# A change to a kernel

A Trainium2 kernel in raw Bass. Each change is traced through the code before it is run; then its result is given, and at the end why.

## The inputs

From the reference program:

~~~python
D_MODEL = 1024
BATCH = 1
SEQ = 2048
DEPTH = 1
DEC_BATCH = 8
DEC_SEQ = 8
PAST_LEN = 8192
PAGE_SIZE = 128
HEAD_DIM = 64
H_A = 8
Q_LORA = 384
KV_LORA = 256
QK_NOPE = 64
QK_ROPE = 32
V_HEAD = 64
H_B = 4
DILATED_PATTERNS = ((128, 1), (512, 4), (2048, 16))
WIN_MAX = 2048
ROT_DIM = HEAD_DIM // 4
H_C = 4
N_MEM = 256
MIX_A = H_A * V_HEAD
MIX_B = H_B * HEAD_DIM
MIX_C = H_C * HEAD_DIM
MIX_WIDTH = MIX_A + MIX_B + MIX_C
ROPE_THETA = 500000.0
EPS = 1e-6
Q_BLOCK = 128
ATT_SCALE = HEAD_DIM ** -0.5
MLA_SCALE = (QK_NOPE + QK_ROPE) ** -0.5
PROJ_SIZES = (Q_LORA, KV_LORA, QK_ROPE, MIX_B, MIX_B, MIX_B, MIX_C, MIX_WIDTH)
D_PROJ = sum(PROJ_SIZES)
SPLIT_POINTS = tuple(int(c) for c in np.cumsum(PROJ_SIZES)[:-1])
kernel_name = 'hymba_mla_dilated_memxattn_decode_step'
_drawn_inputs = setup_inputs
def setup_inputs(seed: int = 0) -> dict:
    key = jax.random.key(seed)
    ks = jax.random.split(key, 21)
    n_pages = PAST_LEN // PAGE_SIZE
    n_used = DEC_BATCH * n_pages
    n_pool = n_used + n_used // 4
    buf_len = min(WIN_MAX, PAST_LEN)
    def normal(k, shape, scale=1.0):
        return jax.random.normal(k, shape, jnp.float32) * scale
    def gain(k, n):
        return 1.0 + normal(k, (DEPTH, n), 0.01)
    page_table = jax.random.permutation(ks[5], n_pool)[:n_used].reshape(DEC_BATCH, n_pages).astype(jnp.int32)
    return {
        'x_prompt': normal(ks[0], (BATCH, SEQ, D_MODEL)),
        'x_sample': normal(ks[1], (DEC_BATCH, DEC_SEQ, D_MODEL)),
        'mem_prompt': normal(ks[2], (BATCH, N_MEM, D_MODEL)),
        'cache_ckv': normal(ks[3], (DEPTH, n_pool, PAGE_SIZE, KV_LORA)),
        'cache_krope': normal(ks[4], (DEPTH, n_pool, PAGE_SIZE, QK_ROPE)),
        'page_table': page_table,
        'cache_win_k': normal(ks[6], (DEPTH, DEC_BATCH, buf_len, H_B, HEAD_DIM)),
        'cache_win_v': normal(ks[7], (DEPTH, DEC_BATCH, buf_len, H_B, HEAD_DIM)),
        'cache_mem_k': normal(ks[8], (DEPTH, DEC_BATCH, N_MEM, H_C, HEAD_DIM)),
        'cache_mem_v': normal(ks[9], (DEPTH, DEC_BATCH, N_MEM, H_C, HEAD_DIM)),
        'norm_in': gain(ks[10], D_MODEL),
        'w_in': normal(ks[11], (DEPTH, D_MODEL, D_PROJ), D_MODEL ** -0.5),
        'q_a_norm': gain(ks[12], Q_LORA),
        'w_uq': normal(ks[13], (DEPTH, Q_LORA, H_A, QK_NOPE + QK_ROPE), Q_LORA ** -0.5),
        'kv_a_norm': gain(ks[14], KV_LORA),
        'w_uk': normal(ks[15], (DEPTH, KV_LORA, H_A, QK_NOPE), KV_LORA ** -0.5),
        'w_uv': normal(ks[16], (DEPTH, KV_LORA, H_A, V_HEAD), KV_LORA ** -0.5),
        'mem_norm': gain(ks[17], D_MODEL),
        'w_mem_kv': normal(ks[18], (DEPTH, D_MODEL, 2 * MIX_C), D_MODEL ** -0.5),
        'w_out': normal(ks[19], (DEPTH, MIX_WIDTH, D_MODEL), MIX_WIDTH ** -0.5),
        'norm_final': 1.0 + normal(ks[20], (D_MODEL,), 0.01),
    }
def setup_inputs(seed=0):
    import zlib
    import numpy as np
    out = dict(_drawn_inputs(seed))
    spreads = {}
    factors = {'cache_ckv': 7.248,
     'cache_krope': 8.0,
     'norm_in': 5.728,
     'q_a_norm': 8.0,
     'kv_a_norm': 5.792,
     'mem_norm': 5.769,
     'norm_final': 5.872}
    for name, (base, spread) in spreads.items():
        noise = np.random.default_rng([zlib.crc32(name.encode()), seed]).standard_normal(out[name].shape)
        drawn = base * np.exp(spread * noise) if base else spread * noise
        out[name] = jnp.asarray(drawn.astype(out[name].dtype))
    for name, factor in factors.items():
        out[name] = (out[name] * factor).astype(out[name].dtype)
    return out
~~~

## The kernel

This version passes the check below. Parts that the changes do not touch are left out, as marked.

~~~python
from contextlib import ExitStack
import numpy as np
import concourse.bass as bass
from concourse import mybir
F32 = mybir.dt.float32
F32R = mybir.dt.float32r
I32 = mybir.dt.int32
ALU = mybir.AluOpType
ACT = mybir.ActivationFunctionType
AXX = mybir.AxisListType.X
P = 128
D = 1024
DK = D // P
SEQ = 2048
NT_PROMPT = SEQ // P
DEC_B, DEC_T = 8, 8
# ... lines 17 to 19 left out
H_A, NOPE, ROPE, VH = 8, 64, 32, 64
QL, KVL = 384, 256
# ... lines 22 to 25 left out
PAGE, N_PAGES, PAST = 128, 64, 8192
# ... lines 27 to 40 left out
    def sb(self, name, shape, dt=F32):
        return self.stack.enter_context(self.nc.sbuf_tensor(f"{self.prefix}_{name}", shape, dt, side=self.side))
    def ps(self, name, shape):
        return self.stack.enter_context(self.nc.psum_tensor(f"{self.prefix}_{name}", shape, F32))
    def sem(self, name):
        self.sems.append(self.nc.alloc_semaphore(f"{self.prefix}_{name}"))
        return self.sems[-1]
# ... lines 48 to 56 left out
def input_projection(nc, io, in_rms, mkT, mv):
    RAW = 3
    with ExitStack() as stack:
# ... lines 60 to 70 left out
        rows = b.sb("rows", [P, 2, D])
# ... lines 72 to 76 left out
        ckv = b.sb("ckv", [P, 2, KVL])
        kr_in = b.sb("kr_in", [P, 2, ROPE])
        kr = b.sb("kr", [P, 2, ROPE])
# ... lines 80 to 99 left out
        w_high, w_low, consts = b.sem("w_high"), b.sem("w_low"), b.sem("consts")
# ... lines 101 to 112 left out
        def _(sp):
            sp.dma_start(gain[:], io["in_gain"]).then_inc(consts, 16)
            sp.dma_start(ident[:], io["ident"]).then_inc(consts, 16)
            sp.dma_start(kv_gain[:], io["kv_gain"].rearrange("(o n) -> o n", o=1).broadcast_to([P, KVL])).then_inc(consts, 16)
            sp.dma_start(q_gain[:], io["q_gain"].rearrange("(o n) -> o n", o=1).broadcast_to([P, QL])).then_inc(consts, 16)
            def load(n, k, u):
                sp.wait_ge(x_low, n + 1)
                sp.wait_ge(rope_done, n + 1)
                sp.dma_start(x_raw[:, u, :, :], io["xT"].rearrange("(k p) t -> p k t", p=P)[:, :, bass.ds(n * P, P)]).then_inc(x_loaded[u], 16)
                sp.dma_start(rot[:, u, :], io["rot"][bass.ds(n * P, P), :]).then_inc(x_loaded[u], 16)
                sp.wait_ge(rows_used, n + 1)
                sp.dma_start(rows[:, u, :], io["x"][bass.ds(n * P, P), :]).then_inc(rows_loaded[u], 16)
# ... lines 125 to 129 left out
            def store(n, u):
                sp.wait_ge(rope_done, n + 3)
                sp.wait_ge(act_evac, NC * n + 2 * NC)
                t = bass.ds(n * P, P)
                sp.dma_start(io["ckv_out"][t, :], ckv[:, u, :]).then_inc(stored, 16)
                sp.dma_start(io["kr_out"][t, :], kr[:, u, :]).then_inc(stored, 16)
# ... lines 136 to 158 left out
        def _(pool):
            def store(n, u):
                t = bass.ds(n * P, P)
# ... lines 162 to 177 left out
        def _(act):
            act.sem_inc(rows_used, 2)
            act.sem_inc(act_evac, NC)
            act.wait_ge(consts, 64)
# ... lines 182 to 229 left out
        def _(dve):
# ... lines 231 to 237 left out
            def tile(n, u, last=False):
                links = [0]
                def link(ins):
                    links[0] += 1
                    ins.then_inc(chain, 1)
                    dve.wait_ge(chain, n * CHAIN + links[0])
                dve.wait_ge(stats_done, n + 1)
                link(dve.tensor_scalar(v[:, u, 0:1], ss[:, u, 0:1], 1.0 / D, EPS, ALU.mult, ALU.add))
# ... lines 246 to 248 left out
                dve.tensor_scalar(v[:, u, 1:3], v[:, u, 1:3], EPS, None, ALU.add).then_inc(v_done, 1)
# ... lines 250 to 254 left out
                dve.tensor_copy(in_rms[:, bass.ds(n, 1)], r[:, u, 0:1]).then_inc(r_done, 1)
                dve.wait_ge(staging_free, n + 1)
                dve.scalar_tensor_tensor(cq[:, u, :], acc[:, 0, 0:QL], r[:, u, 1:2], q_gain[:], ALU.mult, ALU.mult).then_inc(dve_evac, 1)
                dve.scalar_tensor_tensor(ckv[:, u, :], acc[:, 1, 0:KVL], r[:, u, 2:3], kv_gain[:], ALU.mult, ALU.mult).then_inc(dve_evac, 1)
# ... lines 259 to 264 left out
                dve.tensor_tensor(kr[:, u, 0:16], rt[:, 0, :], rt[:, 1, :], ALU.subtract)
                link(dve.tensor_tensor(kr[:, u, 16:32], rt[:, 2, :], rt[:, 3, :], ALU.add))
                dve.wait_ge(act_evac, n * NC + NC + 3)
                c8 = rot[:, u:u + 1, 32:40].broadcast_to([P, 2 * H_B, 8])
                s8 = rot[:, u:u + 1, 40:48].broadcast_to([P, 2 * H_B, 8])
# ... lines 270 to 274 left out
                dve.tensor_tensor(y2, bt[:, 2, :, :], bt[:, 3, :, :], ALU.add).then_inc(rope_done, 1)
# ... lines 276 to 298 left out
            dve.tensor_scalar(mem_v[:], mem_ss[:], 1.0 / D, EPS, ALU.mult, ALU.add).then_inc(mem_mean, 1)
# ... lines 300 to 305 left out
        def _(pe):
# ... lines 307 to 318 left out
            def transposes(n, u):
# ... lines 320 to 322 left out
                groups = [[cq[:, u, 0:P], cq[:, u, P:2 * P], cq[:, u, 2 * P:], ckv[:, u, 0:P]],
                          [ckv[:, u, P:], qc[:, u, 0:P], qc[:, u, P:], kr[:, u, :]],
# ... lines 325 to 361 left out
def prompt_windows_and_memory(nc, io, mkT, mv):
    REC = 256 + 2 * H_B
    NBUF = 4
    with ExitStack() as stack:
# ... lines 366 to 420 left out
        def strided(buf, seg, w, i, q, back, n):
            if seg == "d16":
                return buf[:, :, :].rearrange("p h (m r) -> p h r m", r=16)[:, :, bass.ds(w, 1), :].rearrange("p h o m -> p h (o m)")
            if seg == "d4":
                lo = (q - back) * P
                return buf[:, :, :].rearrange("p h (m r) -> p h r m", r=4)[:, :, bass.ds(i, 1), lo:lo + n].rearrange("p h o m -> p h (o m)")
            return buf[:, :, bass.ds((w - back) * P, n)]
        def token_rows(dram, seg, w, i, q):
            if seg == "d16":
                return dram[0:SEQ, :].rearrange("(m r) c -> r m c", r=16)[bass.ds(w, 1), :, :].rearrange("o m c -> (o m) c")
            if seg == "d4":
                return dram[0:SEQ, :].rearrange("(m r) c -> r m c", r=4)[bass.ds(i, 1), q * P:(q + 1) * P, :].rearrange("o m c -> (o m) c")
            return dram[bass.ds(w * P, P), :]
        @block.sync
        def _(sp):
# ... lines 436 to 440 left out
            def slot(w, i, q, s, seg, stages, first):
                if seg == "d4" and first and q == 0:
                    sp.dma_start(xT[:], blocks(FB_QC)).then_inc(x_loaded, 16)
                if 0 in stages and seg != "mem":
# ... lines 445 to 447 left out
                    for j in range(n):
# ... lines 449 to 451 left out
                        elif seg == "d1":
                            rows = io["wv_out"][bass.ds((w - (n - 1 - j)) * P, P), :]
# ... lines 454 to 460 left out
                if 3 in stages:
# ... lines 462 to 468 left out
                    else:
                        c0 = MIX_A if seg == "d1" else MIX_A + 256
                        sp.dma_start(io["mix"][bass.ds(v * P, P), c0:c0 + 256], out[:, u, :]).then_inc(stored[u], 16)
# ... lines 472 to 476 left out
        def _(pool):
            pool.memset(zeros[:], 0.0).then_inc(zeroed, 1)
            pool.wait_ge(loaded, 64)
            def add_patterns(v, qv, s):
# ... lines 481 to 483 left out
                for g in (1, 2):
                    pool.tensor_tensor(weighted[:, u, g, :].rearrange("p (h d) -> p h d", d=HD), rec[:, qv, g, 0:256].rearrange("p (h d) -> p h d", d=HD),
                                       part[:, qv, g, :].rearrange("p (h o) -> p h o", o=1).broadcast_to([P, H_B, HD]), ALU.mult).then_inc(patterns_weighted, 1)
                pool.wait_ge(patterns_weighted, 2 * v + 2)
                pool.tensor_tensor(added[:, u, :], weighted[:, u, 1, :], weighted[:, u, 2, :], ALU.add).then_inc(pair_added, 1)
# ... lines 489 to 506 left out
        def _(pe):
            pe.wait_ge(loaded, 64)
            def slot(w, i, q, s, seg, stages, first):
                base = s * NT_PROMPT
                if 0 in stages:
                    n, u = blocks_of(seg, q, first), q % 2
                    pe.wait_ge(staged, 2 * base + w * 2 + 2)
                    if not (s == 0 and first and q < 2):
                        pe.wait_ge(masked, base + w - 1)
# ... lines 516 to 520 left out
                if 2 in stages:
                    v, qv = w - 2, (q - 2) % NBUF
                    n, u = blocks_of(seg, qv, first and q >= 2), qv % 2
                    pe.wait_ge(turned_act, base + v + 1)
                    pe.wait_ge(turned_dve, base + v + 1)
                    if seg != "mem":
                        pe.wait_ge(v_loaded[qv], (s * NBUF + (i if q >= 2 else i - 1) + 1) * 32)
                    if not (s == 0 and first and q < 3):
                        pe.wait_ge(out_kept, base + v)
# ... lines 530 to 535 left out
                if 1 in stages:
                    v, qv = w - 1, (q - 1) % NBUF
                    n, u = blocks_of(seg, qv, first and q >= 1), qv % 2
                    pe.wait_ge(exp_done, base + v + 1)
                    if not (s == 0 and first and q < 2):
                        pe.wait_ge(turned_act, base + v)
                        pe.wait_ge(turned_dve, base + v)
                    pe.sem_inc(ready_to_turn, 1)
                    for h in range(H_B):
                        for j in range(2 - n, 2):
                            for lane in range(2):
                                rows = slice(HD * lane, HD * lane + HD)
                                mm = pe.transpose(turned[:, lane, h, j, :], probs[rows, u, h, j * P:(j + 1) * P], ident[rows, rows])
                    mm.then_inc(turned_done, 1)
                if 2 in stages:
                    v, qv = w - 2, (q - 2) % NBUF
                    pe.wait_ge(out_kept, base + v + 1)
                    if not (s == 0 and first and q < 3):
                        pe.wait_ge(result_done, base + v)
# ... lines 555 to 559 left out
        def _(act):
            def slot(w, i, q, s, seg, stages, first):
                base = s * NT_PROMPT
                if 2 in stages:
                    v, u = w - 2, q % 2
                    act.wait_ge(out_done, base + v + 1)
                    if not (s == 0 and first and q < 4):
                        act.wait_ge(back_done, base + v - 1)
                    act.activation(outT[:, u, :, :], outs[:, 0:2, :], ACT.Copy).then_inc(out_kept, 1)
                if 1 in stages:
                    v, qv = w - 1, (q - 1) % NBUF
                    n, u = blocks_of(seg, qv, first and q >= 1), qv % 2
                    act.wait_ge(turned_done, base + v + 1)
                    if not (s == 0 and first and q < 3):
                        act.wait_ge(out_done, base + v - 1)
                    act.activation(probsT[:, u, :, 2 - n:, 0:HD], turned[:, 0, :, 2 - n:, :], ACT.Copy).then_inc(turned_act, 1)
                if 0 in stages:
                    n, u = blocks_of(seg, q, first), q % 2
                    act.wait_ge(biased, base + w + 1)
# ... lines 579 to 588 left out
        def _(dve):
            dve.wait_ge(loaded, 64)
            dve.wait_ge(zeroed, 1)
            def link(ins, done, v):
                ins.then_inc(done, 1)
                dve.wait_ge(done, v + 1)
            def slot(w, i, q, s, seg, stages, first):
                base = s * NT_PROMPT
                if 0 in stages:
                    n, u = blocks_of(seg, q, first), q % 2
                    dve.wait_ge(scores_done, base + w + 1)
                    if not (s == 0 and first and q < 2):
                        dve.wait_ge(turned_done, base + w - 1)
# ... lines 602 to 604 left out
                    add = zeros if seg == "mem" else mask
                    for h in range(H_B):
                        m = dve.tensor_tensor_reduce(probs[:, u, h, (2 - n) * P:], scores[:, u, h % 2, h // 2, (2 - n) * P:],
                                                     add[:, (2 - n) * P:], 1.0, LOWEST, ALU.add, ALU.max,
                                                     rec[:, q, 0, 256 + h:257 + h])
                    m.then_inc(masked, 1)
                    dve.wait_ge(masked, base + w + 1)
                    dve.tensor_scalar(bias[:, u, :], rec[:, q, 0, 256:256 + H_B], -ATT_SCALE, None, ALU.mult).then_inc(biased, 1)
                    if seg == "d1":
# ... lines 614 to 616 left out
                        dve.tensor_tensor(drop[:, q, :, :], maxima,
                                          top[:].rearrange("p (o h) -> p o h", o=1).broadcast_to([P, 3, H_B]), ALU.subtract).then_inc(dropped, 1)
                if 1 in stages:
                    v, qv = w - 1, (q - 1) % NBUF
                    n, u = blocks_of(seg, qv, first and q >= 1), qv % 2
                    dve.wait_ge(turned_done, base + v + 1)
                    if not (s == 0 and first and q < 3):
                        dve.wait_ge(out_done, base + v - 1)
                    dve.tensor_copy(probsT[:, u, :, 2 - n:, HD:], turned[:, 1, :, 2 - n:, :]).then_inc(turned_dve, 1)
                    if seg == "d1":
                        dve.wait_ge(part_done, v + 1)
                        link(dve.tensor_tensor(sums[:, u, :, :], part[:, qv, :, :], rec[:, qv, :, 256 + H_B:], ALU.mult), scaled_sums, v)
                        link(dve.tensor_reduce(total[:, u, :], sums[:, u, :, :].rearrange("p g h -> p h g"), AXX, ALU.add), total_done, v)
                        link(dve.reciprocal(total[:, u, :], total[:, u, :]), inverted, v)
                        dve.tensor_tensor(part[:, qv, :, :], part[:, qv, :, :],
                                          total[:, u, :].rearrange("p (o h) -> p o h", o=1).broadcast_to([P, 3, H_B]), ALU.mult).then_inc(shares, 1)
                if 2 in stages:
                    v, qv = w - 2, (q - 2) % NBUF
                    u = qv % 2
                    dve.wait_ge(back_done, base + v + 1)
                    by_head = lambda ap: ap.rearrange("p (h d) -> p h d", d=HD)
                    share = lambda g: part[:, qv, g, :].rearrange("p (h o) -> p h o", o=1).broadcast_to([P, H_B, HD])
                    if seg in ("d16", "d4"):
                        dve.tensor_copy(rec[:, qv, 0, 0:256], back[:, 0:256]).then_inc(result_done, 1)
                    elif seg == "d1":
# ... lines 642 to 644 left out
                        dve.tensor_tensor(out[:, qv, :], added[:, u, :], weighted[:, u, 0, :], ALU.add).then_inc(result_done, 1)
                    else:
                        link(dve.reciprocal(total[:, u, :], rec[:, qv, 0, 256 + H_B:]), mem_inverted, v)
                        dve.tensor_tensor(out[:, qv, :].rearrange("p (h d) -> p h d", d=HD),
                                          back[:, 0:256].rearrange("p (h d) -> p h d", d=HD),
                                          total[:, u, :].rearrange("p (h o) -> p h o", o=1).broadcast_to([P, H_B, HD]), ALU.mult).then_inc(result_done, 1)
            run(dve, slot, 2)
class SampleState:
    def __init__(self, b):
        rows = H_A * DEC_T
        self.q_lat = b.sb("q_lat", [P, 2, DEC_B, rows])
        self.q_rot = b.sb("q_rot", [P, 4, DEC_B, rows])
# ... lines 657 to 662 stand in the diff
    OUTS_V, OUTS_K, OUTS_Q = 4, 4, 8
    PER = OUTS_V + OUTS_K + OUTS_Q
    Q_ORDER = (0, 4, 6, 1, 5, 7, 2, 3)
    BANKS = 7
# ... lines 667 to 672 left out
    with ExitStack() as stack:
# ... lines 674 to 695 left out
        ckv_new = wq_raw[0:DEC_T].rearrange("p h k n -> p (h k n)")[:, 0:DEC_B * KVL].rearrange("t (b c) -> t b c", c=KVL)
        ckvT_new = b.sb("ckvT_new", [P, 2, NS])
        krT_new = b.sb("krT_new", [ROPE, NS])
        p_new = b.sb("p_new", [Q, DEC_B, DEC_T])
# ... lines 700 to 705 stand in the diff
        by_sample = side[:].rearrange("p (h s t) -> p h s t", s=DEC_B, t=DEC_T)
        wv_loaded, wk_loaded, wq_loaded, rot_loaded, ckv_loaded, cq_loaded = (
            b.sem(n) for n in ("wv_loaded", "wk_loaded", "wq_loaded", "rot_loaded", "ckv_loaded", "cq_loaded"))
# ... lines 709 to 713 left out
        new_loaded, new_rows_loaded, zeroed, pad_stored, cleared = (
            b.sem(n) for n in ("new_loaded", "new_rows_loaded", "zeroed", "pad_stored", "cleared"))
        queried, nope_kept, rot_made, q_rotated, latent_done, latent_kept = (
# ... lines 717 to 722 stand in the diff
        DVE_PER = sum(ON_DVE)
        ACT_PER = PER - DVE_PER
        def kept_on_dve(c, i):
# ... lines 726 to 729 left out
        def _(sp):
            feat = io["featT"].rearrange("(f p) t -> p f t", p=P)
            def load_ckv(c):
                if c:
                    sp.wait_ge(ckv_low, c)
                sp.dma_start(ckv_raw[:], feat[:, FB_CKV:FB_CKV + KK, c * CH:(c + 1) * CH]).then_inc(ckv_loaded, 16)
# ... lines 736 to 750 left out
            for c in range(NCK):
                cols = slice(c * CH, (c + 1) * CH)
                if c + 1 < NCK:
                    load_ckv(c + 1)
                if c == 0:
                    sp.dma_start(cqT[:], feat[:, FB_CQ:FB_CQ + QK, new]).then_inc(new_loaded, 16)
                    sp.dma_start(rotT[64:, :], io["rotT"][:, new]).then_inc(new_loaded, 16)
                    sp.dma_start(w_kT[:], io["w_ukT"]).then_inc(new_loaded, 16)
                    sp.dma_start(new_mask[:], io["new_mask"]).then_inc(new_loaded, 16)
                    sp.dma_start(ckvT_new[:], feat[:, FB_CKV:FB_CKV + 2, new]).then_inc(new_loaded, 16)
# ... lines 761 to 766 stand in the diff
                sp.wait_ge(dve_kept, kept_on_dve(c, 7))
                sp.dma_start(io["mla_k"].rearrange("(g p) t -> p g t", p=P)[:, :, cols], k_nope[:]).then_inc(k_stored, 16)
                if c + 1 < NCK:
# ... lines 770 to 773 left out
                sp.dma_start(io["mla_qn"].rearrange("(g p) t -> p g t", p=P)[:, :, cols], q_nope[:]).then_inc(qn_stored, 16)
            sp.wait_ge(k_stored, 16 * NCK)
            sp.wait_ge(qr_stored, 16 * NCK)
            sp.wait_ge(qn_stored, 16 * NCK)
        @block.gpsimd
# ... lines 779 to 784 stand in the diff
            pool.wait_ge(cleared, 2)
            pool.memset(acc_new[Q:, :, :], 0.0).then_inc(cleared, 1)
            pool.wait_ge(cleared, 3)
            pool.dma_start(io["mix"][SEQ + NS:, :].rearrange("t (s c) -> t s c", c=KVL), acc_new[Q:, 0:D // KVL, :]).then_inc(pad_stored, 16)
            pool.wait_ge(pad_stored, 16)
        @block.tensor
        def _(pe):
# ... lines 792 to 829 left out
            for c in range(NCK):
# ... lines 831 to 860 left out
        def _(act):
            def split_ckv(c):
                act.wait_ge(ckv_loaded, 16 * c + 16)
# ... lines 864 to 894 left out
            for c in range(NCK):
                for i in range(PER):
                    if i == 1 and c:
                        split_cq(c)
                    if i == OUTS_V + OUTS_K + 1 and c + 1 < NCK:
# ... lines 900 to 919 left out
        def _(dve):
# ... lines 921 to 926 left out
            def link(ins, sem, v):
                ins.then_inc(sem, 1)
                dve.wait_ge(sem, v)
            def side_step(what, k):
                if what == "query":
# ... lines 932 to 934 left out
                    heads = lambda rows: rotT[rows, :].rearrange("p (o t) -> p o t", o=1).broadcast_to([32, H_A, NS])
# ... lines 936 to 938 left out
                    for r in range(4):
                        dve.tensor_tensor(by_head(q_rot[32 * r:32 * r + 32, r, :, :]), rot_a[64:96, :, :].rearrange("p h (s t) -> p h s t", t=DEC_T),
                                          rot_b[64:96, :, :].rearrange("p h (s t) -> p h s t", t=DEC_T), ALU.add).then_inc(q_rotated, 1)
                elif what == "score":
                    dve.wait_ge(new_scored, 1)
                    by_new = lambda ap: ap.rearrange("q (s o) -> q s o", o=1).broadcast_to([Q, DEC_B, DEC_T])
                    link(dve.tensor_tensor(p_new[:], side[0:Q, 0:NS].rearrange("q (s t) -> q s t", t=DEC_T),
                                           new_mask[:].rearrange("q (o t) -> q o t", o=1).broadcast_to([Q, DEC_B, DEC_T]), ALU.add), new_link, 1)
# ... lines 947 to 949 left out
                elif what == "turn":
                    dve.wait_ge(new_exp, 1)
                    dve.tensor_reduce(total[0:Q, :], p_new[:], AXX, ALU.add).then_inc(new_summed, 1)
# ... lines 953 to 961 left out
            for k in range(QK):
                for m, (gs, ns) in enumerate(QPARTS):
                    dve.wait_ge(wq_high, 3 * k + m + 1)
                    heads = lambda w: w[:, k, gs, :].rearrange("p g (h n) -> p (g h) n", n=ns.stop - ns.start)
# ... lines 966 to 971 stand in the diff
                        split_cq(c)
                    if i == OUTS_V + OUTS_K + 1 and c + 1 < NCK:
                        split_ckv(c + 1)
# ... lines 975 to 986 left out
                    else:
# ... lines 988 to 991 left out
                        else:
# ... lines 993 to 996 left out
                            dve.tensor_tensor(q_rope[:, u, :], turned_cos[:, u, :], turned_sin[:, u, :], ALU.add).then_inc(roped, 1)
                    if (c, i) in SIDE:
                        side_step(*SIDE[c, i])
def prompt_latent_attention(nc, io, val):
    SB = 4
    CH = SB * P
# ... lines 1003 to 1044 left out
    with ExitStack() as stack:
# ... lines 1046 to 1053 left out
        both = b.sb("both", [P, 2, SB, VH])
# ... lines 1055 to 1065 left out
        consts, k_loaded, q_loaded0, q_loaded1 = (b.sem(n) for n in ("consts", "k_loaded", "q_loaded0", "q_loaded1"))
# ... lines 1067 to 1080 left out
        def _(sp):
# ... lines 1082 to 1108 left out
            sp.dma_start(ident[:], io["ident"]).then_inc(consts, 16)
# ... lines 1110 to 1144 left out
        def _(pe):
# ... lines 1146 to 1169 left out
            def turn(u, p):
                i = UNITS[u][1]
                r = ring_at["turn", u, p]
                if r == 0:
                    pe.wait_ge(consts, 16)
                pe.wait_ge(exp_done, SB * u + SB)
                slot_free(r)
                for kb in range(2):
                    at = 2 * p + kb
                    for j in range(max(0, at - SB * i) if i or at > 1 else 0, SB):
                        for lane in range(2):
                            rows = slice(64 * lane, 64 * lane + 64)
                            mm = pe.transpose(turned[:, r % 2, lane, (kb * SB + j) * 64:(kb * SB + j + 1) * 64],
# ... lines 1183 to 1212 left out
        def kept_lanes(u, p, lane):
# ... lines 1214 to 1216 left out
            if first == 0:
                dst = probsT[:, g % 2, :, :].rearrange("p b (j l) -> p (b j) l", l=P)[:, :, 64 * lane:64 * lane + 64]
                src = turned[:, r % 2, lane, :].rearrange("p (m l) -> p m l", l=64)
            else:
                dst = probsT[:, g % 2, :, :].rearrange("p b (j l) -> p b j l", l=P)[:, :, first:, 64 * lane:64 * lane + 64]
                src = turned[:, r % 2, lane, :].rearrange("p (b j l) -> p b j l", b=2, l=64)[:, :, first:, :]
# ... lines 1223 to 1263 left out
        def _(dve):
# ... lines 1265 to 1272 left out
            def keep_scores(m):
# ... lines 1274 to 1279 left out
                if c < i:
                    add = zero[:].broadcast_to([P, CH])
                elif i == 0 and j == 0:
                    add = mask[:, CH - P:]
                else:
                    add = mask[:, CH - n:CH]
# ... lines 1286 to 1288 left out
                dve.tensor_tensor_reduce(probs[i][:, j, c * CH:c * CH + n], scores[:, m % 2, 0:n], add, -MLA_SCALE, -LOWEST,
                                         ALU.add, ALU.min, low).then_inc(masked, 1)
# ... lines 1291 to 1303 left out
            def finish(u):
# ... lines 1305 to 1311 left out
                dve.tensor_tensor(both[:, u % 2, :, :], both[:, u % 2, :, :], halves[:, :, 1, :], ALU.add).then_inc(turned_dve, 1)
# ... lines 1313 to 1316 left out
                dve.tensor_tensor(out[:, u % 2, :, :], both[:, u % 2, :, :], inv[:, s].rearrange("p (j o) -> p j o", o=1).broadcast_to([P, SB, VH]), ALU.mult).then_inc(result_done, 1)
# ... lines 1318 to 1327 left out
class LateWeights:
    PAGES_AHEAD = 5
    def __init__(self, b):
        self.ckv = b.sb("ckv", [P, self.PAGES_AHEAD, 8, KVL])
        self.gain = b.sb("gain", [P, DK])
        self.raw = self.ckv[:, 0:4, :, :].rearrange("p r (k m) c -> p (r k) (m c)", k=2)
        spare = self.ckv[:, 4, :, :].rearrange("p m c -> p (m c)")
        self.x = spare[:, 0:D].rearrange("p (k t) -> p k t", t=P)
        self.junk, self.y, self.rows = spare[:, D:], self.raw[:, 0, :], self.raw[:, 1:3, :]
        self.gate_loaded, self.x_loaded = b.sem("gate_loaded"), b.sem("x_loaded")
def sample_attention(nc, io, sample, late):
    GK = 8 * PAGE
    NG = PAST // GK
    NP = DEC_B * NG
    Q = H_A * DEC_T
    W = H_B * DEC_T
    AHEAD = late.PAGES_AHEAD
# ... lines 1345 to 1359 left out
    tiles_of = lambda n: REST_TILES if ITEMS[n][0] == "rest" else M
    M = GK // P
    HALF = M // 2
    PG = GK // PAGE
# ... lines 1364 to 1372 stand in the diff
        ckv = late.ckv
        kr = b.sb("kr", [P, AHEAD, M * ROPE])
        keysT = b.sb("keysT", [P, 2, 2, GK])
        krT = b.sb("krT", [P, 2, M * ROPE])
# ... lines 1377 to 1379 left out
        q_lat, q_rot, nb, total, acc = sample.q_lat, sample.q_rot, sample.nb, sample.total, sample.acc
        shrink = b.sb("shrink", [P, NP])
        part = b.sb("part", [P, NP])
# ... lines 1383 to 1402 left out
        result = keysT[0:W, 0, :, :].rearrange("q c (s k) -> q (c s) k", k=KVL)
        scores = b.ps("scores", [P, 2, 512])
        turned = b.ps("turned", [P, 4, 512])
        p_turned = b.ps("p_turned", [P, HALF, P])
# ... lines 1407 to 1413 stand in the diff
        scores_done, max_done, biased, exp_done, p_done, pT_dve, pT_act, pv_done, total_done, acc_done = (
            b.sem(n) for n in ("scores_done", "max_done", "biased", "exp_done", "p_done", "pT_dve", "pT_act", "pv_done", "total_done", "acc_done"))
        stats_turned, fin_link, fin_exp, w_turned, dve_scaled, act_scaled, lat_turned, lat_kept, out_done, out_kept, stored = (
            b.sem(n) for n in ("stats_turned", "fin_link", "fin_exp", "w_turned", "dve_scaled", "act_scaled", "lat_turned", "lat_kept",
# ... lines 1418 to 1423 left out
            b.sem(n) for n in ("win_stats", "win_link", "win_exp", "win_turned", "win_dve", "win_act", "win_summed", "win_kept", "win_stored"))
        block = stack.enter_context(nc.Block())
        CONSTS = 3
        K_LOADS, V_LOADS = (DEC_T + 2) * 16, (DEC_T + 3) * 16
# ... lines 1428 to 1435 stand in the diff
                sp.dma_start(ident2[h * Q:(h + 1) * Q, :], io["ident"][h * Q:(h + 1) * Q, h * Q:(h + 1) * Q]).then_inc(consts, 16)
            for dst, f in ((qbT, FB_QB), (kbT, FB_KB), (qcT, FB_QC)):
                sp.dma_start(dst[:], feat[:, f:f + 2, new]).then_inc(win_consts, 16)
            sp.dma_start(own_head[:], io["own_head"]).then_inc(win_consts, 16)
# ... lines 1440 to 1463 left out
            sp.wait_ge(pv_done, past_item[NP - 5] + 1)
            sp.wait_ge(k_turned, 4 * past_item[NP - 5] + 4)
            sp.dma_start(late.x, io["xT"].rearrange("(k p) t -> p k t", p=P)[:, :, 0:P]).then_inc(late.x_loaded, 16)
            for i in range(4):
                sp.wait_ge(pv_done, past_item[NP - 4 + i] + 1)
# ... lines 1469 to 1480 left out
            sp.wait_ge(stored, 16)
            sp.wait_ge(win_stored, 16 * 2 * H_B)
        @block.gpsimd
# ... lines 1484 to 1493 stand in the diff
                rows = bass.IndirectOffsetOnAxis(ap=rows_of[:, n:n + 1], axis=0)
                pool.indirect_dma_start(kr[:, u, :], None, kr_rows, rows).then_inc(kr_loaded[u], 16)
                if n >= AHEAD:
                    pool.wait_ge(pv_done, past_item[n - AHEAD] + 1)
                pool.indirect_dma_start(ckv[:, u, :, :].rearrange("p m c -> p (m c)"), None, ckv_rows, rows).then_inc(ckv_loaded[u], 16)
        @block.tensor
        def _(pe):
            def turn_keys(n):
                kind, s, g = ITEMS[n]
                first = WIN_TILES if kind == "rest" else 0
                if kind == "past":
                    l = past_of(n)
                    pe.wait_ge(ckv_loaded[l % AHEAD], 16 * (l // AHEAD + 1))
                    rows = ckv[:, l % AHEAD, :, :]
# ... lines 1508 to 1562 left out
            def value(n):
# ... lines 1564 to 1575 left out
                values = v_rows[:, s % 2, :, :] if kind == "win" else ckv[:, past_of(n) % AHEAD, :, :]
# ... lines 1577 to 1581 left out
            pe.wait_ge(ident_loaded, 16)
# ... lines 1583 to 1594 left out
            pe.wait_ge(consts, 16 * CONSTS)
# ... lines 1596 to 1687 left out
        def _(dve):
            def link(ins, sem, v):
                ins.then_inc(sem, 1)
                dve.wait_ge(sem, v)
# ... lines 1692 to 1696 left out
            def turn_rope(n):
                dve.wait_ge(kr_loaded[n % AHEAD], 16 * (n // AHEAD + 1))
                if n >= 2:
                    dve.wait_ge(scores_done, past_item[n - 2] + 1)
                dve.transpose(krT[:, n % 2, :], kr[:, n % AHEAD, :]).then_inc(kr_turned, 1)
            def maxima(n):
# ... lines 1703 to 1705 left out
                if kind != "past":
# ... lines 1707 to 1710 left out
                    link(dve.tensor_tensor_reduce(probs[:, u, :, :].rearrange("p j k -> p (j k)")[:, 0:hi - lo], scores[:, u, 0:hi - lo], ways_mask[:, lo:hi],
                                                  1.0, LOWEST, ALU.add, ALU.max, gmax[:, u:u + 1]), max_done, n + 1)
# ... lines 1713 to 1721 left out
            def accumulate(n):
# ... lines 1723 to 1731 left out
                dve.scalar_tensor_tensor(total[:, s:s + 1], total[:, s:s + 1], shrink[:, l:l + 1], part[:, l:l + 1], ALU.mult, ALU.add)
                dve.scalar_tensor_tensor(acc[:, s, :], acc[:, s, :], shrink[:, l:l + 1], outs[:, 0:KVL], ALU.mult, ALU.add).then_inc(acc_done, 1)
            dve.memset(ways[:], 1.0).then_inc(ways_set, 1)
            dve.memset(ways_mask[:], 0.0).then_inc(ways_set, 1)
            dve.memset(q_win[:], 0.0).then_inc(q_zero, 1)
# ... lines 1737 to 1746 stand in the diff
                for dst, src in ((q_win, qbT), (q_mem, qcT)):
                    for c in range(2):
                        dve.tensor_tensor(dst[:, c, :, 0:W].rearrange("p s (h t) -> p s h t", t=DEC_T),
                                          src[:, c, :].rearrange("p (s o t) -> p s o t", o=1, t=DEC_T).broadcast_to([P, DEC_B, H_B, DEC_T]),
                                          own_head[:, c * H_B:(c + 1) * H_B].rearrange("p (o h u) -> p o h u", o=1, u=1).broadcast_to([P, DEC_B, H_B, DEC_T]),
                                          ALU.mult).then_inc(q_made, 1)
                dve.wait_ge(ways_loaded, 96)
                dve.tensor_scalar(ways[:], ways[:], 1.0, None, ALU.max).then_inc(ways_link, 1)
# ... lines 1755 to 1763 stand in the diff
                    keep_probs(n - 1)
                if n + 1 < N:
                    for c in range(2):
                        keep_keys(n + 1, c)
                maxima(n)
                if ITEMS[n][0] == "past" and past_of(n) + 2 < NP:
                    turn_rope(past_of(n) + 2)
# ... lines 1771 to 1776 left out
            three = lambda ap: ap.rearrange("s (o q) -> s o q", o=1).broadcast_to([DEC_B, 3, Q])
# ... lines 1778 to 1786 left out
            link(dve.tensor_tensor(den_win[:], z_win[:, 0, :], z_win[:, 1, :], ALU.add), win_link, 6)
            link(dve.tensor_tensor(den_win[:], den_win[:], z_win[:, 2, :], ALU.add), win_link, 7)
# ... lines 1789 to 1795 left out
            both = lambda ap: ap.rearrange("s (o q) -> s o q", o=1).broadcast_to([DEC_B, 2, Q])
# ... lines 1797 to 1799 left out
            link(dve.tensor_tensor(den[:], zT[:, 0, :], zT[:, 1, :], ALU.add), fin_link, 5)
# ... lines 1801 to 1804 left out
            dve.tensor_tensor(acc_win[:, 0, :, :], acc_win[:, 0, :, :],
                              share_win[:, 0, :].rearrange("p (s o) -> p s o", o=1).broadcast_to([P, DEC_B, KVL]), ALU.mult).then_inc(win_dve, 1)
# ... lines 1807 to 1818 left out
def output_projection(nc, io, in_rms, late):
    with ExitStack() as stack:
# ... lines 1821 to 1825 left out
        x_raw, junk, out, rows = late.x, late.junk, late.y, late.rows
# ... lines 1827 to 1836 left out
        consts, w_high, w_low = b.sem("consts"), b.sem("w_high"), b.sem("w_low")
# ... lines 1838 to 1847 left out
        def _(sp):
            sp.dma_start(ident[:], io["ident"]).then_inc(consts, 16)
            sp.dma_start(f_gain[:], io["final_gain"].rearrange("(o n) -> o n", o=1).broadcast_to([P, D])).then_inc(consts, 16)
            def load_x(n):
                sp.wait_ge(x_low, n + 1)
                sp.dma_start(x_raw, io["xT"].rearrange("(k p) t -> p k t", p=P)[:, :, bass.ds(n * P, P)]).then_inc(x_loaded, 16)
            def load(n, u):
                t = bass.ds(n * P, P)
# ... lines 1856 to 1875 left out
        def _(pool):
            pool.sem_inc(out_free, 1)
            with pool.Fori(0, NT) as n:
                pool.wait_ge(normed, n + 3)
                pool.dma_start(io["y_out"][bass.ds(n * P, P), :], out).then_inc(stored, 16)
                pool.wait_ge(stored, n * 16 + 16)
                pool.sem_inc(out_free, 1)
        def run(eng, slot, then=None):
# ... lines 1884 to 1928 left out
        def _(dve):
# ... lines 1930 to 1938 left out
            def split(n, u):
                dve.wait_ge(x_high, n + 1)
                dve.tensor_tensor(x_lo[:], x_raw, x_hi[:].bitcast(F32), ALU.subtract)
                dve.tensor_copy(rms[:, u:u + 1], in_rms[:, bass.ds(n, 1)]).then_inc(x_low, 1)
# ... lines 1943 to 1949 left out
            dve.wait_ge(consts, 32)
            def slot(n, k, u, front=True, ahead=True, back=True):
# ... lines 1952 to 1961 left out
                if back:
                    w = 1 - u
                    dve.wait_ge(rows_loaded[w], k * 16 + 16 * u)
                    for c in range(2):
                        dve.wait_ge(y_done, n * 2 + c)
                        part = rows[:, w, c * 512:(c + 1) * 512]
                        dve.tensor_tensor(part, part, y[:, c, :], ALU.add).then_inc(summed, 1)
                    dve.wait_ge(squared, n)
                    dve.tensor_scalar(v[:, w:w + 1], ss[:, w:w + 1], 1.0 / D, EPS, ALU.mult, ALU.add).then_inc(meansq, 1)
# ... lines 1971 to 1977 left out
        def _(pe):
# ... lines 1979 to 2015 left out
            pe.wait_ge(consts, 32)
# ... lines 2017 to 2025 left out
def program(nc, io):
    with ExitStack() as stack:
# ... lines 2028 to 2036 left out
        sample = SampleState(Buffers(nc, sample_stack, "sample", side="right"))
        with ExitStack() as prompt_stack:
            b = Buffers(nc, prompt_stack, "prompt")
            val = b.sb("val", [P, NT_PROMPT, H_A, VH])
            prompt_latent_projections(nc, io, val, sample)
            prompt_latent_attention(nc, io, val)
        late = LateWeights(Buffers(nc, stack.enter_context(ExitStack()), "late"))
        sample_attention(nc, io, sample, late)
# ... lines 2045 to 2050 left out
    rows = [16 * (16 * g + p % 16) + p // 16 for g in range(6) for p in range(P)] + list(range(1536, WIN + DEC_T))
    mult = np.zeros((DEC_T, len(rows)), np.float32)
    at = {r: j for j, r in enumerate(rows)}
# ... lines 2054 to 2058 left out
def constants():
    pos = np.concatenate([np.arange(SEQ), PAST + np.arange(NS) % DEC_T, np.zeros(TOK - SEQ - NS)])
# ... lines 2061 to 2063 left out
    mult = window_multiplicity()
# ... lines 2065 to 2076 left out
OUTS = {"y_out": (TOK, D), "ckv_out": (TOK, KVL), "kr_out": (TOK, ROPE), "wk_out": (TOK, 256), "wv_out": (TOK, 256),
        "mk_out": (NMEM, 256), "mv_out": (NMEM, 256)}
def kernel(x_prompt, x_sample, mem_prompt, cache_ckv, cache_krope, page_table, cache_win_k, cache_win_v,
# ... lines 2080 to 2092 left out
    data = {
# ... lines 2094 to 2099 left out
        "cache_ckv": f(cache_ckv)[0], "cache_kr": f(cache_krope)[0], "pages": f(page_table).reshape(1, -1),
# ... lines 2101 to 2106 left out
    arrays, io = {}, {}
# ... lines 2108 to 2110 left out
        io[name] = nc.dram_tensor(f"in_{name}", a.shape, mybir.dt.from_np(a.dtype), kind="ExternalInput").ap()
    for name, shape in OUTS.items():
        io[name] = nc.dram_tensor(name, shape, F32, kind="ExternalOutput").ap()
    for name, shape in SCRATCH.items():
        io[name] = nc.dram_tensor(name, shape, F32).ap()
    program(nc, io)
    res = run_bass_kernel_spmd(nc, [arrays], core_ids=[0]).results[0]
    y, ckv, kr, wk, wv, mk, mvo = (np.asarray(res[n]) for n in OUTS)
    new = slice(SEQ, SEQ + NS)
    return (y[:SEQ].reshape(1, SEQ, D), y[new].reshape(DEC_B, DEC_T, D),
            ckv[:SEQ].reshape(1, 1, SEQ, KVL), kr[:SEQ].reshape(1, 1, SEQ, ROPE),
            wk[:SEQ].reshape(1, 1, SEQ, H_B, HD), wv[:SEQ].reshape(1, 1, SEQ, H_B, HD),
            mk.reshape(1, 1, NMEM, H_C, HD), mvo.reshape(1, 1, NMEM, H_C, HD),
            ckv[new].reshape(1, DEC_B, DEC_T, KVL), kr[new].reshape(1, DEC_B, DEC_T, ROPE),
            wk[new].reshape(1, DEC_B, DEC_T, H_B, HD), wv[new].reshape(1, DEC_B, DEC_T, H_B, HD))
~~~

## The check

Each version is built for the chip and then run in the instruction-level simulator with its race detector on. The run must end, and the outputs must be finite and agree with the reference within bounds. A version can fail by a data race, a semaphore race, a deadlock, NaN or inf, wrong values, a read of memory that it has not written, or a refusal by the build. The simulator fills memory that was never written with NaN and refuses most reads of bytes that still belong to an earlier tile.

## Change 1, to the kernel above

~~~diff
--- before.py
+++ after.py
@@ -657,6 +657,7 @@
         self.nb = b.sb("nb", [P, DEC_B, PAST // (8 * PAGE) + 1])
         self.total = b.sb("total", [P, DEC_B])
         self.acc = b.sb("acc", [P, DEC_B, KVL])
+        self.rows_of = b.sb("rows_of", [P, DEC_B * (PAST // (8 * PAGE))], I32)
 def prompt_latent_projections(nc, io, val, sample):
     CH = 512
     NCK = SEQ // CH
@@ -700,6 +701,11 @@
         top_new = b.sb("top_new", [Q, DEC_B])
         pT_new = b.sb("pT_new", [DEC_T, DEC_B, Q])
         ident = b.sb("ident", [P, P])
+        PG = 8
+        N_PAGES = DEC_B * PAST // PAGE
+        M_ROWS = PG * PAGE // P
+        pages = b.sb("pages", [P, N_PAGES], I32)
+        lane, lane16 = b.sb("lane", [P, 1], I32), b.sb("lane16", [P, 1], I32)
         q_lat, q_rot, nb, total, acc_new = sample.q_lat, sample.q_rot, sample.nb, sample.total, sample.acc
         acc = b.ps("acc", [P, BANKS, CH])
         side = b.ps("side", [P, CH])
@@ -717,6 +723,7 @@
             b.sem(n) for n in ("queried", "nope_kept", "rot_made", "q_rotated", "latent_done", "latent_kept"))
         new_scored, new_link, new_exp, new_summed, new_turned, new_kept, new_valued, value_kept = (
             b.sem(n) for n in ("new_scored", "new_link", "new_exp", "new_summed", "new_turned", "new_kept", "new_valued", "value_kept"))
+        paged, laned = b.sem("paged"), b.sem("laned")
         NEW_LOADS = 7
         block = stack.enter_context(nc.Block())
         ON_DVE = [i < 8 and i % 2 == 1 or i >= 8 and Q_ORDER[i - 8] >= 4 for i in range(PER)]
@@ -761,6 +768,8 @@
                     sp.dma_start(krT_new[:], io["featT"][FB_KR * P:FB_KR * P + ROPE, new]).then_inc(new_loaded, 16)
                     sp.dma_start(ident[:], io["ident"]).then_inc(new_loaded, 16)
                 if c == 1:
+                    for j in range(PG):
+                        sp.dma_start(pages[16 * j:16 * j + 16, 0:N_PAGES - PG + 1], io["pages"][:, j:N_PAGES - PG + 1 + j].broadcast_to([16, N_PAGES - PG + 1])).then_inc(paged, 16)
                     sp.wait_ge(queried, 1)
                     sp.dma_start(ckv_new, io["ckv_out"][new, :].rearrange("(b t) c -> t b c", t=DEC_T)).then_inc(new_rows_loaded, 16)
                 sp.wait_ge(act_kept, kept_on_act(c, 7))
@@ -779,6 +788,8 @@
         def _(pool):
             pool.memset(q_rot[:], 0.0).then_inc(zeroed, 1)
             pool.wait_ge(zeroed, 1)
+            pool.iota(lane[:], pattern=[[0, 1]], base=0, channel_multiplier=1).then_inc(laned, 1)
+            pool.wait_ge(laned, 1)
             pool.memset(nb[Q:, :, 0:1], -NEG).then_inc(cleared, 1)
             pool.wait_ge(cleared, 1)
             pool.memset(total[Q:, :], 0.0).then_inc(cleared, 1)
@@ -966,6 +977,11 @@
                     dve.tensor_tensor(heads(wq_lo), wq_raw[:, :, k, ns], heads(wq_hi).bitcast(F32), ALU.subtract).then_inc(wq_low, 1)
             dve.wait_ge(rot_loaded, 128)
             for c in range(NCK):
+                if c == NCK - 1:
+                    dve.wait_ge(laned, 1)
+                    link(dve.tensor_scalar(lane16[:], lane[:], PAGE // M_ROWS - 1, None, ALU.bitwise_and), laned, 2)
+                    dve.wait_ge(paged, 16 * PG)
+                    dve.tensor_scalar(sample.rows_of[:], pages[:].rearrange("p (g j) -> p g j", j=PG)[:, :, 0], float(PAGE // M_ROWS), lane16[:, 0:1], ALU.mult, ALU.add)
                 cols = slice(c * CH, (c + 1) * CH)
                 for i in range(PER):
                     if i == 1 and c:
@@ -1364,9 +1380,7 @@
     new = slice(SEQ, SEQ + NS)
     with ExitStack() as stack:
         b = Buffers(nc, stack, "dec")
-        pages = b.sb("pages", [P, NP * PG], I32)
-        rows_of = b.sb("rows_of", [P, NP], I32)
-        lane, lane16 = b.sb("lane", [P, 1], I32), b.sb("lane16", [P, 1], I32)
+        rows_of = sample.rows_of
         ident = b.sb("ident", [P, P])
         ident2 = b.sb("ident2", [P, Q])
         w_v = b.sb("w_v", [P, H_A * 2, VH])
@@ -1407,7 +1421,7 @@
         outs = b.ps("outs", [P, 512])
         halves_turned = (p_turned[:].rearrange("p j k -> p (j k)")[:, 0:HALF * Q].rearrange("p (j q) -> p j q", q=Q),
                          outs[:, KVL:].rearrange("p (j q) -> p j q", q=Q))
-        paged, ident_loaded, consts, laned, indexed = (b.sem(n) for n in ("paged", "ident_loaded", "consts", "laned", "indexed"))
+        ident_loaded, consts = b.sem("ident_loaded"), b.sem("consts")
         ckv_loaded = [b.sem(f"ckv_loaded{i}") for i in range(AHEAD)]
         kr_loaded = [b.sem(f"kr_loaded{i}") for i in range(AHEAD)]
         k_turned, k_act, k_dve, kr_turned = (b.sem(n) for n in ("k_turned", "k_act", "k_dve", "kr_turned"))
@@ -1428,8 +1442,6 @@
         @block.sync
         def _(sp):
             feat = io["featT"].rearrange("(f p) t -> p f t", p=P)
-            for j in range(PG):
-                sp.dma_start(pages[16 * j:16 * j + 16, 0:NP * PG - PG + 1], io["pages"][:, j:NP * PG - PG + 1 + j].broadcast_to([16, NP * PG - PG + 1])).then_inc(paged, 16)
             sp.dma_start(ident[:], io["ident"]).then_inc(ident_loaded, 16)
             sp.dma_start(w_v[:], io["w_uv"].rearrange("h (k p) n -> p (h k) n", p=P)).then_inc(consts, 16)
             for h in range(2):
@@ -1484,10 +1496,10 @@
         def _(pool):
             ckv_rows = io["cache_ckv"].rearrange("n (r m) c -> (n r) (m c)", m=M)
             kr_rows = io["cache_kr"].rearrange("n (r m) d -> (n r) (m d)", m=M)
-            pool.iota(lane[:], pattern=[[0, 1]], base=0, channel_multiplier=1).then_inc(laned, 1)
-            pool.wait_ge(laned, 1)
-            pool.wait_ge(indexed, 1)
-            for n in range(NP):
+            rows = bass.IndirectOffsetOnAxis(ap=rows_of[:, 0:1], axis=0)
+            pool.indirect_dma_start(ckv[:, 0, :, :].rearrange("p m c -> p (m c)"), None, ckv_rows, rows).then_inc(ckv_loaded[0], 16)
+            pool.indirect_dma_start(kr[:, 0, :], None, kr_rows, rows).then_inc(kr_loaded[0], 16)
+            for n in range(1, NP):
                 u = n % AHEAD
                 if n >= AHEAD:
                     pool.wait_ge(kr_turned, n - AHEAD + 1)
@@ -1737,10 +1749,6 @@
             dve.memset(q_mem[:], 0.0).then_inc(q_zero, 1)
             dve.wait_ge(ways_set, 2)
             dve.memset(ways_mask[Q:, WAYS - DEC_T:], NEG).then_inc(ways_set, 1)
-            dve.wait_ge(laned, 1)
-            link(dve.tensor_scalar(lane16[:], lane[:], PAGE // M - 1, None, ALU.bitwise_and), laned, 2)
-            dve.wait_ge(paged, 16 * PG)
-            dve.tensor_scalar(rows_of[:], pages[:].rearrange("p (g j) -> p g j", j=PG)[:, :, 0], float(PAGE // M), lane16[:, 0:1], ALU.mult, ALU.add).then_inc(indexed, 1)
             def window_queries():
                 dve.wait_ge(q_zero, 2)
                 dve.wait_ge(win_consts, 64)
@@ -1755,9 +1763,9 @@
                 dve.wait_ge(ways_log, 1)
                 dve.scalar_tensor_tensor(ways_mask[:], ways[:], 1.0 / ATT_SCALE, ways_mask[:], ALU.mult, ALU.add).then_inc(ways_link, 1)
                 dve.wait_ge(ways_link, 2)
-            turn_rope(0)
             for c in range(2):
                 keep_keys(0, c)
+            turn_rope(0)
             turn_rope(1)
             for n in range(N):
                 if n:
~~~

### Trace

1. The diff, hunk by hunk.
   - `SampleState` gains `rows_of` `[P, 64]` I32, 256 bytes per partition.
   - `prompt_latent_projections` gains the names `PG`, `N_PAGES`, `M_ROWS`, and the buffers `pages` `[P, 512]`, `lane` and `lane16`.
   - It gains the semaphores `paged` and `laned`.
   - Its sync queue issues eight `pages` loads at c == 1.
   - Its pool queue gains the `iota` and a wait.
   - Its vector queue computes `lane16` and `rows_of` before the trips of c == NCK - 1.
   - `sample_attention` loses its own buffers, semaphores, page loads, iota and index arithmetic.
   - Its pool gathers item 0 first, ckv before kr, with no wait, and loops from 1.
   - Its `turn_rope(0)` moves behind `keep_keys(0, 0)` and `keep_keys(0, 1)`.

2. Constants. Old: `NG` = 8192/1024 = 8, `NP` = 64, `PG` = 1024/128 = 8, `M` = 8. New: `N_PAGES` = 8*8192/128 = 512 = NP*PG, `M_ROWS` = 8*128/128 = 8. `PAGE // M_ROWS` = 16 and the mask is 15, as before. The local `N_PAGES` hides the module's 64. The printed lines of this function use only the local one, after its assignment.

3. Does the arithmetic read unwritten columns of `pages`? Load j writes partitions 16j to 16j+15, columns 0 to 504, from source columns j to 504+j. For j = 7 the source ends at column 511, inside 512. Columns 505 to 511 stay unwritten. The read `rearrange("p (g j) -> p g j", j=PG)[:, :, 0]` touches 0, 8, ..., 504. The last, 504, is written, and all 128 partitions are covered by j = 0..7. Output width 64 matches `rows_of`. No unwritten byte is read.

4. Are the loads complete before that read? Each adds 16 to `paged`, so eight add 128, and `dve.wait_ge(paged, 16 * PG)` asks for 128. The Trainium skill's page "DMA: Bandwidth & Descriptors" warns about intermediate counts on a shared semaphore; here the wait asks for the sum of everything ever posted, so each load has landed in full.

5. The lane values. Pool: `pool.iota(lane[:], ...)` adds 1 to `laned`, then waits for 1. Vector: waits for 1, then `link(tensor_scalar(lane16...), laned, 2)` adds the second and waits for 2. The vector increment cannot precede the iota's, because it stands behind the wait for 1. The pool wait for 1 is therefore met by the iota's increment alone. The next op reads `lane16` as a `[P, 1]` scalar. "VectorE: DVE Perf Modes" says that such a same-engine read can be stale without a semaphore; the link's wait for 2 sits between the two. `link(ins, sem, v)` in this function has the matching three-argument form.

6. Operand legality. The operands are int32 in SBUF at partition 0: a bitwise and with an immediate, then multiply by 16.0 and add `lane16`. The instructions and dtypes are those removed from the later function. The largest index is 639*16+15 = 10239, far below 2^24, so the fp32 ALU is exact.

7. Could the vector queue at c == 3 stall for ever on `paged`? NCK = 2048/512 = 4. The sync queue issues the loads at c == 1, before `sp.wait_ge(queried, 1)`. Ahead of them stand c = 0's waits, those on the kept counters among them, and, inside `load_ckv(2)`, `ckv_low` at 2. The second `ckv_low` comes from `split_ckv(1)`, called at i == 9 of c = 0. The vector queue reaches the new wait with c = 0, 1, 2 issued, so it owes nothing to sync's c = 0. DMAs do not wait on compute once issued. For `laned`, the pool has only the `q_rot` memset ahead of the iota. No cycle appears.

8. Added neighbours. On the pool, the iota is between the wait on `zeroed` and the memset of `nb[Q:]`; it writes only `lane`. On the vector engine, the four lines stand between trip c = 2 and c = 3 and write only `lane16` and `rows_of`, which no other printed line there touches.

9. The cross-function handoff. The `rows_of` write carries no increment, whereas the old one raised `indexed` for the pool. What orders it before the gather's read? The write lies in the block of `prompt_latent_projections`; the read lies in that of `sample_attention`, with the whole of `prompt_latent_attention` between. The other fields handed over, `q_lat`, `q_rot`, `nb`, `total`, `acc`, cross the same block ends. Behind the `rows_of` write the vector queue still executes all of c = 3, including ops such as the q_rope add that raise `roped`, which other engines consume. "PSUM — Partial Sum Buffer" states that VectorE's queue is strict FIFO. The write is far behind by the time that block closes.

10. Lifetime of `rows_of`. It belongs to the `sample` buffers, created on the right side before `prompt_stack` and passed to both functions. `val` and the `prompt_stack` buffers cannot take its bytes while it is live. `pages` and the lanes die with the projections function, after the vector engine's last read. `ckv_new` aliases `wq_raw`, not `pages`.

11. The first gathers. `ckv[:, 0]` is 8*256*4 = 8 KiB per partition and `kr[:, 0]` is 256 words, in slot 0, raising `ckv_loaded[0]` and `kr_loaded[0]` once each. At n = 5, u = 0: the pool waits `kr_turned` >= 1 and `pv_done` for item 0, then posts the second 16. The PE wait for l = 0 is 16 and for l = 5 is 32. The counts are unchanged. Nothing removed with `indexed` guarded slot 0; its only printed waiter was the pool.

12. Does moving `turn_rope(0)` close a cycle? The vector engine now waits for the PE's turned keys of item 0 first. The PE's `turn_keys(0)` in its printed lines waits only for `ckv_loaded`; `turned` has 4 banks, and one item's keys, 2 chunks by 1024 columns, are 4 x 512 words, so all fit without a score. The scores, the readers of `krT`, can wait for `kr_turned` afterwards. The steady loop has this order too: `keep_keys(n + 1, c)` precedes later rope turns. The remaining PE lines are left out. `turn_rope(0)` writes `krT` slot 0 and `turn_rope(1)` slot 1, both still before the first `maxima`, so `kr_turned` counts 1, 2 in order.

13. Space. The projections function grows by 2048 + 4 + 4 bytes plus 256 in `sample`, about 2.3 KiB; its total cannot be formed from the printed lines. The aliasing of `ckv_new` onto `wq_raw` hints at some care over space. `sample_attention` shrinks by about 2 KiB. Other uses of `pages`, `lane` or `indexed` in unprinted lines cannot be seen.

14. Weighing. The riskiest new access is the unwaited gather through `rows_of[:, 0:1]`; it is closed by the block ends and the in-order vector queue of step 9. The reordered `turn_rope(0)` has no visible path back to itself. Residual doubt lies in the space of the projections function and in left-out PE waits. The forecast is a pass.

Verdict before the run: it passes the check (chance of passing: 86 in 100).

### Result

The version passed the check. It also gave the right result on a Trainium2 chip.

## Why change 1 passed

A near version failed with a data race:

~~~text
RaceCondition: Serialization hazard (Pool instruction with Q7 core 4 writing SBUF partitions 64-79 then Pool instruction with Q7 core 0 writing SBUF partitions 64-79): the earlier instruction is Pool instruction #236 and engine Pool is only synchronized with Pool instructions through #235 when the current instruction issues; two Q7 cores both reading, or both writing, the same 16 SBUF partitions at the same time can corrupt data and hang the Pool engine (seen on trn2 hardware). Make the Pool engine wait for the earlier instruction's completion before it issues the current one.
Earlier instruction:
[cut]
~~~

From that version to this one:

~~~diff
--- before.py
+++ after.py
@@ -788,6 +788,7 @@
         def _(pool):
             pool.memset(q_rot[:], 0.0).then_inc(zeroed, 1)
+            pool.wait_ge(zeroed, 1)
             pool.iota(lane[:], pattern=[[0, 1]], base=0, channel_multiplier=1).then_inc(laned, 1)
-            pool.wait_ge(zeroed, 1)
+            pool.wait_ge(laned, 1)
             pool.memset(nb[Q:, :, 0:1], -NEG).then_inc(cleared, 1)
             pool.wait_ge(cleared, 1)
~~~

The easiest break is on the Pool queue. `pool.iota(lane[:], ...)` covers 128 partitions from partition 0, so core 4 writes partitions 64-79. The next Pool instruction, `pool.memset(nb[Q:, :, 0:1], -NEG)`, starts at partition Q = 64, so core 0 writes those same partitions. The two write different buffers, but the rule concerns the cores. It comes from the message: two Q7 cores writing the same 16 partitions at once "can corrupt data and hang the Pool engine".

The line `pool.wait_ge(laned, 1)` after the iota keeps them apart. The near version lacks it and has `pool.wait_ge(zeroed, 1)` there, which covers only the `q_rot` memset. That fits the message: Pool is synchronized through #235, likely that memset, while #236, likely the iota, is still open when the `nb` memset issues. The part naming the pair is cut.

In the passing version the wait on `zeroed` precedes the iota and the wait on `laned` follows it, so each of the two full-height writes is complete before `nb[Q:]` is touched. The skill's GPSIMD page agrees that consecutive Pool instructions are no barrier between cores.

The trace in hindsight. The forecast was right. No step closed the real risk, though: step 5 took the pool wait only as semaphore counting, and step 8 looked at the iota's neighbours but only at which buffer it writes, not which core serves partitions 64-79 when the start moves from 0 to 64. Step 14 named the gather as riskiest instead. The pass settles the doubts on space in the projections function, the left-out PE waits behind the moved `turn_rope(0)`, and the `rows_of` handoff across blocks. Steps 12 and 13 rested on left-out lines, and step 9 on the unprinted ordering at block ends. No second fault was named.

To carry over. When a Pool compute instruction is inserted beside one whose operand starts at another partition, map the Q7 cores from each start and check that a completion wait on the inserted instruction itself stands before the next one, even if the buffers differ.
